# A change to a kernel

A Trainium2 kernel in raw Bass. Each change is traced through the code before it is run; then its result is given, and at the end why.

## The inputs

From the reference program:

~~~python
D_MODEL = 1024
BATCH = 1
SEQ = 512
DEPTH = 1
DEC_BATCH = 8
DEC_SEQ = 1
PAST_LEN = 1024
PAGE_SIZE = 128
POOL_WIDTH = 256
POOL_WINDOWS = (2, 4, 8, 16)
POOL_GROUPS = len(POOL_WINDOWS)
POOL_GROUP_DIM = POOL_WIDTH // POOL_GROUPS
POOL_BUF = max(POOL_WINDOWS) - 1
ATTN_HEADS = 6
HEAD_DIM = 64
ATTN_WIDTH = ATTN_HEADS * HEAD_DIM
DILATED = ((128, 1), (512, 4), (2048, 16))
ATTN_REACH = max(w for w, _ in DILATED)
ATTN_BLOCK = 128
CONV_WIDTH = D_MODEL - POOL_WIDTH - ATTN_WIDTH
CONV_KERNEL = 31
CONV_BUF = CONV_KERNEL - 1
MIX_WIDTH = POOL_WIDTH + ATTN_WIDTH + CONV_WIDTH
IN_PROJ_WIDTH = POOL_WIDTH + 3 * ATTN_WIDTH + 2 * CONV_WIDTH
N_EXPERTS = 32
TOP_K = 4
D_EXPERT = D_MODEL
SWIGLU_ALPHA = 1.702
SWIGLU_LIMIT = 7.0
MOE_BLOCK = 128
DEEPNORM_ALPHA = (2 * DEPTH) ** 0.25
DEEPNORM_BETA = (8 * DEPTH) ** -0.25
LN_EPS = 1e-5
kernel_name = "hymba_pool_dilated_conformer_moe_step"
~~~

The reference program's inputs, by name, type and shape:

~~~text
x_prompt: float32 [1, 512, 1024]
x_sample: float32 [8, 1, 1024]
state_pool: float32 [1, 8, 15, 256]
state_conv: float32 [1, 8, 30, 384]
cache_attn_k: float32 [1, 8, 1024, 6, 64]
cache_attn_v: float32 [1, 8, 1024, 6, 64]
w_in: float32 [1, 1024, 2176]
pool_w: float32 [1, 4, 64, 64]
pool_scale: float32 [1, 256]
conv_w: float32 [1, 31, 384]
conv_b: float32 [1, 384]
conv_ln_g: float32 [1, 384]
conv_ln_b: float32 [1, 384]
w_o: float32 [1, 1024, 1024]
ln1_g: float32 [1, 1024]
ln1_b: float32 [1, 1024]
router_w: float32 [1, 1024, 32]
router_b: float32 [1, 32]
expert_w_in: float32 [1, 32, 1024, 2048]
expert_b_in: float32 [1, 32, 2048]
expert_w_out: float32 [1, 32, 1024, 1024]
expert_b_out: float32 [1, 32, 1024]
ln2_g: float32 [1, 1024]
ln2_b: float32 [1, 1024]
~~~

## The kernel

This version passes the check below. Parts that the changes do not touch are left out, as marked.

~~~python
import math
from contextlib import ExitStack
import numpy as np
import concourse.bass as bass
from concourse import mybir
F32 = mybir.dt.float32
BF16 = mybir.dt.bfloat16
F16 = mybir.dt.float16
I32 = mybir.dt.int32
U32 = mybir.dt.uint32
ALU = mybir.AluOpType
ACT = mybir.ActivationFunctionType
AX = mybir.AxisListType
P = 128
D = 1024
KT = D // P
SEQ = 512
NS = 8
R = SEQ + NS
HALF = R // 2
NT = SEQ // P
# ... lines 22 to 51 left out
LAST_TILES = (4, 0, 1, 2, 3)
# ... lines 53 to 127 left out
SCORED_AT, PROBS_AT, VALUES_AT, SUMS_AT, WO4_AT, TURN4_AT, LOGITS4_AT, RANK4_AT = 0, 4, 6, 8, 10, 13, 15, 18
PART_AT = (3, 5, 9, 13, 14, 17, 19, 22)
REST_AT = 25
WO_ORDER = (0, 1, 5, 6, 7, 2, 3, 4)
NPART = 5
def attention_steps():
    steps = []
    for n in range(NSTEPS + 5):
        if n >= 5 and (n - 5) % (2 * NT) == 2 * NT - 1:
            steps.append(f"pv{(n - 5) // (2 * NT)}")
        steps += [name for name, at in (("scored", SCORED_AT), ("probs", PROBS_AT), ("sa", VALUES_AT), ("sy", SUMS_AT), ("wo4", WO4_AT),
                                        ("x4", TURN4_AT), ("l4", LOGITS4_AT), ("r4", RANK4_AT)) if at == n]
        steps += [f"part{c}" for c in range(2 * NT) if PART_AT[c] == n]
    return steps
STEPS = FIRST_STEPS + attention_steps() + [f"wo{i}" for i in range(NT)]
STEP = {name: i for i, name in enumerate(STEPS)}
def slots():
    at = {name: [("pair", i % 2)] for i, name in enumerate(FIRST_STEPS)}
    for i in range(NH // 2):
        at[f"pv{i}"] = [("pair", 0)]
    half = 0
    for name in STEPS[len(FIRST_STEPS):]:
        if name in ("wo4", "sa"):
            at[name] = [("half", 0), ("half", 1)]
        elif name[:2] not in ("pv", "wo"):
            at[name] = [("half", half)]
            half = 1 - half
    for i in range(NT):
        at[f"wo{i}"] = [("pair", 1 - i % 2)]
    used, table = {}, {}
    for name in STEPS:
        table[name] = [(b, used.get(b, 0)) for b in at[name]]
        for b in at[name]:
            used[b] = used.get(b, 0) + 1
    return table, used
SLOTS, USED = slots()
class Chain:
    def __init__(self, eng, sem, base=0):
        self.eng, self.sem, self.base, self.n = eng, sem, base, 0
    def mark(self, ins):
        self.n += 1
        ins.then_inc(self.sem, 1)
        return self.n
    def wait(self, n=None):
        self.eng.wait_ge(self.sem, self.base + (self.n if n is None else n))
    def do(self, ins):
        self.mark(ins)
        self.wait()
def layer(nc, xT, x_prompt, x_sample, pool_prefix, conv_prefix, state_pool, state_conv, cache_k, cache_v,
          w_in, pool_w, chan, w_o, ln1_g, ln1_b, router_w, router_b, e_in, e_brow, e_out, e_bout,
          ln2_g, ln2_b, consts, lists0, pbias,
          y_prompt, y_sample, p_pool, p_conv, p_k, p_v, s_pool, s_conv, s_k, s_v):
    x1_dram = nc.dram_tensor("x1_rows", [R, D], F32).ap()
    acc_dram = nc.dram_tensor("acc_rows", [R, D], F32).ap()
    q_dram = nc.dram_tensor("sample_queries", [NS, ATTW], F32).ap()
    lists_dram = nc.dram_tensor("list_rows", [GS, NE * MAXQ, 2], F32).ap()
    with ExitStack() as outer:
        def keep(name, shape, dt=F32):
            return outer.enter_context(nc.sbuf_tensor(name, shape, dt))
        def sem(name):
            return outer.enter_context(nc.semaphore(name))
        ring = keep("ring", [P, UNITS, 2048])
        cst = keep("cst", [P, NCONST])
        lists = keep("lists", [P, NE * MAXQ, 2])
        brow = keep("brow", [P, NQ, 2, QC], BF16)
        drow = keep("drow", [P, D], BF16)
        jobs = keep("jobs", [1, 6, NJT], I32)
        count = keep("job_count", [1, 1], I32)
        def C(name, rows=P):
# ... lines 197 to 202 stand in the diff
            src = e_in[bass.ds(e, 1), j] if j < KT else e_out[bass.ds(e, 1), j - KT]
            eng.dma_start(ring[:, j], src.rearrange("o p n -> p (o n)")).then_inc(unit_in[j], 16)
        first_block(nc, locals())
        moe_block(nc, locals())
def first_block(nc, o):
    xT, x_prompt, x_sample, w_in, w_o, cache_k, cache_v, state_pool, state_conv = (
        o[k] for k in "xT x_prompt x_sample w_in w_o cache_k cache_v state_pool state_conv".split())
    ring, lists, lists_in, more_lists_in, jobs, count, brow, drow, C, load_unit = (
        o[k] for k in "ring lists lists_in more_lists_in jobs count brow drow C load_unit".split())
    x1_dram, acc_dram, lists_dram, q_dram = o["x1_dram"], o["acc_dram"], o["lists_dram"], o["q_dram"]
    flat = ring[:, :, :].rearrange("p c n -> p (c n)")
    win = flat[:, 0:KT * PROJ]
    ATTN_IN = POOLW + 3 * ATTW
    wtile = win.rearrange("p (t k n) -> p t k n", k=KT, n=P)
    def tiles_of(lo, hi):
        first = (lo - ATTN_IN) // P if lo >= ATTN_IN else (2 * CONVW + lo) // P
        return slice(first, first + (hi - lo) // P)
    pb = flat[:, 0:NH * SEQ].rearrange("p (h q) -> p h q", h=NH)
    sc0 = NH * SEQ
    sc = flat[:, sc0:sc0 + 2 * SEQ].rearrange("p (u q) -> p u q", u=2)
    pr = flat[:, sc0 + 2 * SEQ:sc0 + 5 * SEQ].rearrange("p (u q) -> p u q", u=3)
    pt0 = sc0 + 5 * SEQ
    assert pt0 <= KT * 2 * CONVW
    pt = flat[:, pt0:pt0 + 2 * NT * SEQ].rearrange("p (u j q) -> p u j q", u=2, j=NT)
    wo0 = pt0 + 2 * NT * SEQ
    hole = KT * PROJ
    def wo(k):
        at = hole if k == NPART - 1 else wo0 + (k if k < NPART - 1 else k - 1) * D
        return flat[:, at:at + D]
    kc0 = 6 * 4096 - NS * 2 * ATTW
    assert wo0 + (KT - 1) * D <= hole and hole + D <= kc0
    kc = flat[:, kc0:].rearrange("p (b t f) -> p b t f", b=NS, t=2)
    vc = kc
    with ExitStack() as ctx:
        def sb(name, shape, dt=F32):
            return ctx.enter_context(nc.sbuf_tensor(name, shape, dt))
        def bsem(name):
            return ctx.enter_context(nc.semaphore(name))
        xt = sb("xt", [P, KT, R])
        late = xt[:, :, :].rearrange("p k r -> p (k r)")
        l1g, l1b = late[:, 0:D], late[:, D:2 * D]
        x1t = late[:, 2 * D:4 * D].rearrange("p (u k r) -> p u k r", u=2, k=KT)
        mix = sb("mix", [P, KT, R])
        scr = mix[:, 2:4, :]
        scr2 = mix[:, 4:6, :]
        prod = mix[:, 2:4, :].rearrange("p a r -> p (a r)")[:, 0:2 * ATTW].rearrange("p (t f) -> p t f", t=2)
        up = sb("up", [P, 2, PBUF + R])
        qkv = sb("qkv", [P, 6 * R + 2 * FF])
        qT = qkv[:, 0:3 * R].rearrange("p (i r) -> p i r", i=3)
        kT = qkv[:, 3 * R:6 * R].rearrange("p (i r) -> p i r", i=3)
        v = qkv[:, 6 * R:6 * R + (NT + 1) * ATTW].rearrange("p (i f) -> p i f", f=ATTW)
        btok = qkv[:, 6 * R:]
        conv = sb("conv", [P, 3 * R + 3 * (CBUF + R) + 3 * R])
        sig = conv[:, 0:3 * R].rearrange("p (i r) -> p i r", i=3)
        u = conv[:, 3 * R:6 * R + 3 * CBUF].rearrange("p (i r) -> p i r", i=3)
        cy = conv[:, 6 * R + 3 * CBUF:9 * R + 3 * CBUF].rearrange("p (i r) -> p i r", i=3)
        rst = u[:, 0, 0:R]
        x1 = conv[:, 0:NT * D].rearrange("p (u n) -> p u n", u=NT)
        qb = flat[:, pt0:pt0 + NS * ATTW].rearrange("p (s f) -> p s f", s=NS)
        ktok = sb("ktok", [P, 2, ATTW])
        row8 = sb("row8", [NS, D])
        ksam, qsam = row8[:, 0:ATTW], row8[:, ATTW:2 * ATTW]
        x1t4 = late[:, 3 * D:3 * D + KT * NS].rearrange("p (k r) -> p k r", k=KT)
        chan = sb("chan_sb", [P, NCHAN])
        pw = sb("pw", [P, 2, P])
        ppre = sb("ppre", [P, 2, NS, PBUF])
        cpre = sb("cpre", [P, 3, NS, CBUF])
        rw = sb("rw", [P, KT, NE])
        rb = sb("rb", [1, NE])
# ... lines 272 to 344 left out
        s_exp = bsem("sample_exp")
        s_neg = bsem("sample_negmax")
        s_prob = bsem("sample_prob")
        qk_done = bsem("qk_done")
        s_max = bsem("row_max")
        exp_done = bsem("exp_done")
        s_recip = bsem("row_recip")
        normed = bsem("normed")
        tr_done = bsem("tr_done")
        pt_done = bsem("pt_done")
        pv_even = bsem("pv_even")
        x1_ready = bsem("x1_ready")
        x1_sent = bsem("x1_sent")
        q_sent = bsem("sample_queries_sent")
        heads_kept = bsem("sample_heads_kept")
        probs_zero = bsem("sample_probs_zero")
        bf_ready = bsem("bf16_constants_ready")
        x1T_done = bsem("x1T_done")
        x1T_ready = bsem("x1T_ready")
        lg_done = bsem("lg_done")
        top_neg = bsem("top_neg")
        top_exp = bsem("top_exp")
        m_ready = bsem("members_ready")
        rank_done = bsem("rank_done")
        counted = bsem("counted")
        ranks_read = bsem("ranks_read")
        split = bsem("bias_split_steps")
        brow_ready = bsem("brow_ready")
        placed_in_lists = bsem("placed_in_lists")
        listed = bsem("listed")
        placed_ready = bsem("placed_ready")
        ordered = bsem("counts_in_order")
        fields_ready = bsem("fields_ready")
        fields_turned = bsem("fields_turned")
        dve = bsem("dve_chain")
        act = bsem("act_chain")
        pool = bsem("pool_chain")
        def stepped(eng, name):
            eng.wait_ge(pe_step, STEP[name] + 1)
        def freed(name, n=0):
            kind, i = SLOTS[name][n][0]
            return pair_free[i] if kind == "pair" else half_free[i]
        def emptied(eng, name):
            for n, (_, nth) in enumerate(SLOTS[name]):
                eng.wait_ge(freed(name, n), nth + 1)
        def rows(i):
            return P if i < NT else NS
        def halves(ap):
            return ap.rearrange("p (h r) -> p h r", h=2)
        block = ctx.enter_context(nc.Block())
        @block.sync
        def _(sp):
            def proj_cols(name, lo, hi):
                sp.dma_start(wtile[:, tiles_of(lo, hi)], w_in[:, lo // P:hi // P]).then_inc(ld[name], 16)
            c0 = POOLW + 3 * ATTW
            sp.dma_start(xt[:, :, 0:HALF], xT[:, :, 0:HALF]).then_inc(ld["xt"], 16)
            proj_cols("gate0", c0 + CONVW, c0 + CONVW + P)
            sp.dma_start(xt[:, :, HALF:], xT[:, :, HALF:]).then_inc(ld["xt2"], 16)
            proj_cols("a0", c0, c0 + P)
            sp.dma_start(chan[:, :], o["chan"]).then_inc(ld["chan"], 16)
            for i in (1, 2):
                proj_cols(f"gate{i}", c0 + CONVW + i * P, c0 + CONVW + (i + 1) * P)
                proj_cols(f"a{i}", c0 + i * P, c0 + (i + 1) * P)
            proj_cols("pool", 0, POOLW)
            proj_cols("k", POOLW + ATTW, POOLW + 2 * ATTW)
            proj_cols("q", POOLW, POOLW + ATTW)
            proj_cols("v", POOLW + 2 * ATTW, POOLW + 3 * ATTW)
            for lo, hi, t, step in ((0, P, 0, 1), (0, 96, 1, 4), (96, P, 1, 16)):
                first = {1: PAST - P, 4: 512, 16: 0}[step]
# ... lines 414 to 419 stand in the diff
            keep_p, keep_c = PBUF, CBUF
            sp.dma_start(o["p_pool"][0, 0], st[0:keep_p, 0:POOLW]).then_inc(stored, 16)
            sp.dma_start(o["s_pool"][0, :, keep_p - 1], st[keep_p:keep_p + NS, 0:POOLW]).then_inc(stored, 16)
            sp.dma_start(o["p_conv"][0, 0], st[0:keep_c, POOLW:]).then_inc(stored, 16)
            sp.dma_start(o["s_conv"][0, :, keep_c - 1], st[keep_c:keep_c + NS, POOLW:]).then_inc(stored, 16)
            emptied(sp, "qs")
            sp.dma_start(q_dram, qsam).then_inc(q_sent, 16)
            sp.wait_ge(q_sent, 16)
            sp.dma_start(qb, q_dram.unsqueeze(0).broadcast_to([P, NS, ATTW])).then_inc(ld["qb"], 16)
            sp.dma_start(flat[:, wo0:wo0 + (NPART - 1) * D].rearrange("p (k n) -> p k n", n=D), w_o[:, 0:NPART - 1]).then_inc(ld["wo"], 16)
            sp.dma_start(wo(NPART - 1), w_o[:, NPART - 1]).then_inc(ld["wo"], 16)
            emptied(sp, "ks")
            sp.dma_start(o["s_k"][0, :, 0].rearrange("b h d -> b (h d)"), ksam).then_inc(k_stored[0], 16)
            def store_v(i):
                emptied(sp, f"v{i}")
                sp.dma_start(o["p_v"][0, 0, i * P:(i + 1) * P].rearrange("r h d -> r (h d)"), v[:, i]
                             ).then_inc(stored, 16)
            def store_k(i):
                emptied(sp, f"kt{i}")
                sp.dma_start(o["p_k"][0, 0, i * P:(i + 1) * P].rearrange("r h d -> r (h d)"), ktok[:, i % 2]
                             ).then_inc(k_stored[i % 2], 16)
            for i in range(NT):
                store_v(i)
                store_k(i)
                if i == 0:
                    sp.wait_ge(conv_out, 1)
                    sp.dma_start(x1, x_prompt[0].rearrange("(i p) n -> p i n", p=P)).then_inc(ld["xr"], 16)
            emptied(sp, f"v{NT}")
            sp.dma_start(o["s_v"][0, :, 0].rearrange("b h d -> b (h d)"), v[0:NS, NT]).then_inc(stored, 16)
            stepped(sp, f"v{NT}")
            sp.wait_ge(scored, 1)
            for lo, hi, t, step in ((0, P, 0, 1), (0, 96, 1, 4), (96, P, 1, 16)):
                first = {1: PAST - P, 4: 512, 16: 0}[step]
                sp.dma_start(vc[lo:hi, :, t, :],
                             cache_v[:, first:first + step * (hi - lo):step, :].rearrange("b p f -> p b f")
                             ).then_inc(ld["vc"], 16)
            sp.dma_start(flat[:, wo0 + (NPART - 1) * D:wo0 + (KT - 1) * D].rearrange("p (k n) -> p k n", n=D), w_o[:, NPART:]
                         ).then_inc(ld["wo2"], 16)
            sp.dma_start(l1g, o["ln1_g"].partition_broadcast(P)).then_inc(ld["l1"], 16)
            sp.dma_start(l1b, o["ln1_b"].partition_broadcast(P)).then_inc(ld["l1"], 16)
            sp.wait_ge(sn_done, 1)
            sp.wait_ge(k_stored[0], 48)
            sp.dma_start(row8[:, :], x_sample[:, 0]).then_inc(ld["xr4"], 16)
            stepped(sp, "sa")
            for j in range(9, UNITS):
                load_unit(sp, 0, j)
            sp.wait_ge(qk_done, nsteps)
            for part in range(3):
                sp.dma_start(qkv[part * NE:(part + 1) * NE, 0:D], o["e_bout"][0]).then_inc(ld["bout"], 16)
            stepped(sp, "pv2")
            sp.wait_ge(exp_done, nsteps)
            sp.wait_ge(normed, nsteps)
            for j in range(4):
                load_unit(sp, 0, j)
            stepped(sp, f"wo{NT - 1}")
            for j in range(4, 9):
                load_unit(sp, 0, j)
            sp.wait_ge(stored, 16 * (NT + 1 + 4))
            sp.wait_ge(copied, 48)
            sp.wait_ge(k_stored[1], 32)
            sp.wait_ge(listed, 16 * TOPK * (NT + 1))
            for c in (0, 2):
                sp.dma_start(lists[c * GS:(c + 1) * GS, 0:NE * JG], lists_dram[:, 0:NE * JG]).then_inc(lists_in, 16)
            for c in range(NQ):
                sp.dma_start(lists[c * GS:(c + 1) * GS, NE * JG:], lists_dram[:, NE * JG:]).then_inc(more_lists_in, 16)
        @block.gpsimd
        def _(gp):
            ch = Chain(gp, pool)
            nc.gpsimd.memset(u[:, :, 0:CBUF], 0.0).then_inc(zeroed, 1)
# ... lines 489 to 514 left out
            def list_rows(i, nth):
# ... lines 516 to 518 left out
                for k in range(TOPK):
                    nc.gpsimd.indirect_dma_start(
                        out=lists_dram.rearrange("s q c -> (s q) c"),
                        out_offset=bass.IndirectOffsetOnAxis(ap=spots[0:rows(i), i, k:k + 1], axis=0),
                        in_=pairs[0:rows(i), i, k], in_offset=None,
# ... lines 524 to 550 left out
        def _(a):
            def small_load(name, dst, src):
                a.dma_start(dst, src).then_inc(ld[name], 16)
# ... lines 554 to 563 left out
            def evac(name, dst, src, scale=1.0, func=ACT.Copy):
                stepped(a, name)
                nc.scalar.activation(dst, src, func, scale=scale).then_inc(freed(name), 1)
            for i in range(3):
                evac(f"gate{i}", halves(sig[:, i]), bank(f"gate{i}")[:, :, 0:HALF], func=ACT.Sigmoid)
            def evac_v(i):
                evac(f"v{i}", v[0:rows(i), i], bank(f"v{i}")[0:rows(i), 0, 0:ATTW])
# ... lines 571 to 616 left out
            def ln1_root(i, nth):
                a.wait_ge(var_ready, nth)
                nc.scalar.activation(mv[0:rows(i), 3:4], mv[0:rows(i), 1:2], ACT.Sqrt).then_inc(rstd_ready, 1)
            def x1_store(i, nth):
                a.wait_ge(x1_ready, nth)
                src = x1[:, i] if i < NT else row8[:, :]
                a.dma_start(x1_dram[i * P:i * P + rows(i)], src).then_inc(x1_sent, 16)
                a.dma_start(acc_dram[i * P:i * P + rows(i)], src).then_inc(x1_sent, 16)
            def top_exps(i, nth):
                m = rows(i)
# ... lines 627 to 688 left out
        def _(pe):
            def begin(name):
                for n, (_, nth) in enumerate(SLOTS[name]):
# ... lines 692 to 753 left out
            def project_v(i):
                b = begin(f"v{i}")
                for k in range(KT):
                    mm = nc.tensor.matmul(b[0:rows(i), 0, 0:ATTW], xt[:, k, i * P:i * P + rows(i)],
# ... lines 758 to 844 left out
            def router_logits(dst, xT_of, x_wait):
                nc.tensor.matmul(dst, C("ones", 1)[:, 0:dst.shape[0]], rb[:, :], start=True, stop=False)
                for k in range(KT):
                    x_wait(k)
                    mm = nc.tensor.matmul(dst, xT_of(k), rw[:, k], start=False, stop=k == KT - 1)
# ... lines 850 to 958 left out
            for j in range(NT + 1):
                mm = nc.tensor.matmul(bS[0][:, (NT + 2) * NE:(NT + 3) * NE], trib[0:rows(j), 1], memb[0:rows(j), j],
                                      start=j == 0, stop=j == NT)
            for j in range(NT + 1):
                mm = nc.tensor.matmul(bS[0][0:NE, (NT + 3) * NE:(NT + 3) * NE + 1], memb[0:rows(j), j],
                                      trib[0:rows(j), 1, 0:1], start=j == 0, stop=j == NT)
# ... lines 965 to 975 left out
        def _(d):
# ... lines 977 to 1023 left out
            def double(lo, i, src, dst, w):
                p = slice(lo, P)
                ch.mark(V.tensor_tensor(dst[p, i, w:SEQ], src[p, i, w:SEQ], src[p, i, 0:SEQ - w], ALU.add))
                ch.do(V.tensor_copy(dst[p, i, 0:w], src[p, i, 0:w]))
# ... lines 1028 to 1107 left out
            def moments1(i):
                m = rows(i)
# ... lines 1110 to 1115 left out
            def normal1(i, nth):
                m = rows(i)
# ... lines 1118 to 1151 left out
            def choose_experts(i, nth, logits):
                m = rows(i)
# ... lines 1154 to 1164 left out
            def weigh(i, nth):
                m = rows(i)
# ... lines 1167 to 1169 left out
            def place_in_lists(i, nth, ranks):
                m = rows(i)
# ... lines 1172 to 1308 left out
                choose_experts(i, i + 2, bS[0][:, 0:NE])
            def listed_after(i):
                weigh(i, i + 2)
                d.wait_ge(rank_done, i + 1)
                place_in_lists(i, i + 2, bS[1][:, i * NE:(i + 1) * NE])
            ln1(0)
            ln1(1)
            ln1(2)
            route(0)
            ln1(3)
            listed_after(0)
            for i in range(1, NT):
                route(i)
                listed_after(i)
            d.wait_ge(counted, 1)
            job_table()
            job_rows()
            ch.wait()
def moe_block(nc, o):
    ring, lists, lists_in, more_lists_in, brow, drow, jobs, count, C, sem, load_unit, unit_in = (
        o[k] for k in "ring lists lists_in more_lists_in brow drow jobs count C sem load_unit unit_in".split())
    x1_dram, acc_dram = o["x1_dram"], o["acc_dram"]
    x1_quarters = x1_dram.rearrange("r (c n) -> (r c) n", n=QC)
    with ExitStack() as ctx:
        def sb(name, shape, dt=F32):
            return ctx.enter_context(nc.sbuf_tensor(name, shape, dt))
        def bsem(name):
            return ctx.enter_context(nc.semaphore(name))
        xq = sb("xq", [P, 2, JG, QC])
        xgT = sb("xgT", [P, JG, KT, GS])
        hid = sb("hid", [P, JG, FT, GS])
        y = sb("y", [P, 2, 2, D])
        gg = sb("gg", [P, JG, QC])
        uu = sb("uu", [P, JG, QC])
        ss = sb("ss", [P, JG, QC])
        chosen = sb("chosen", [P, GS], BF16)
        chosen_down = sb("chosen_down", [P, GS], BF16)
        idx4 = sb("idx4", [P, AHEAD, JG], I32)
        gate4 = sb("gate4", [P, AHEAD, JG])
        row4 = sb("row4", [P, AHEAD, JG], I32)
        l2g = sb("l2g", [P, D])
        l2b = sb("l2b", [P, D])
        fin = sb("fin", [P, NT + 1, D])
        zeros = sb("zeros", [P, 1], BF16)
        bn2 = sb("bn2", [P, 2, 2, 6])
        mv2 = sb("mv2", [P, NT + 1, 5])
        pu = ctx.enter_context(nc.psum_tensor("pu", [P, JG, 2, QC], F32))
        rest = ctx.enter_context(nc.psum_tensor("rest", [P, 3, 512], F32))
        flat = rest[:, :, :].rearrange("p b n -> p (b n)")
        py = flat[:, 0:JG * QC].rearrange("p (j n) -> p j n", n=QC)
        up_done = bsem("up_done")
        down_done = bsem("down_done")
        pu_read = bsem("pu_read")
        g_ready = bsem("gate_in_sbuf")
        sig_done = bsem("sigmoid_done")
        h_ready = bsem("hidden_ready")
        hid_ready = bsem("hidden_turned")
        chosen_ready = bsem("chosen_ready")
        chosen_down_ready = bsem("chosen_down_ready")
        named = bsem("named")
        gathered = bsem("gathered")
        turned = bsem("rows_turned")
        y_done = bsem("y_done")
        y_free = bsem("y_free")
        scattered = bsem("scattered")
        gathers = bsem("gathers_begun")
        xq_zero = bsem("xq_zero")
        xq_half_zero = bsem("xq_half_zero")
        ln2_in = bsem("ln2_in")
# ... lines 1378 to 1389 stand in the diff
            return P if i < NT else NS
        def load_sums(eng, i):
            eng.dma_start(fin[0:rows(i), i], acc_dram[i * P:i * P + rows(i)]).then_inc(acc_in[i], 16)
        def job_count(eng):
            return eng.value_load(count[0:1, 0:1], min_val=NE, max_val=MAXJ)
        block = ctx.enter_context(nc.Block())
        @block.sync
        def _(sp):
            def expert_of(b):
                return sp.value_load(jobs[0:1, 3, bass.ds(b, 1)], min_val=0, max_val=NE - 1)
            first = expert_of(1)
            for k in range(KT):
                sp.wait_ge(up_done, k + 1)
                load_unit(sp, first, k)
            sp.dma_start(l2g[:, :], o["ln2_g"].partition_broadcast(P)).then_inc(ln2_in, 16)
            sp.dma_start(l2b[:, :], o["ln2_b"].partition_broadcast(P)).then_inc(ln2_in, 16)
            last = job_count(sp)
            with sp.Fori(1, MAXJ) as u:
                with sp.If(u + 1 < last):
                    e = expert_of(u + 1)
                    for k in range(KT):
                        sp.wait_ge(up_done, KT * u + k + 1)
                        load_unit(sp, e, k)
                with sp.Else():
                    sp.nop()
                with sp.If(u < last):
                    e = expert_of(u)
                    for q in range(FT // 2):
                        sp.wait_ge(down_done, FT // 2 * u + q + 1)
                        load_unit(sp, e, KT + q)
                with sp.Else():
                    sp.nop()
# ... lines 1422 to 1435 stand in the diff
                return gp.value_load(jobs[0:1, 5, b], min_val=0, max_val=JG)
            def before(b):
                return gp.value_load(jobs[0:1, 4, b], min_val=1, max_val=JG * MAXJ)
            def each_group(groups, f, j=0):
                f(j)
                if j + 1 < JG:
                    with gp.If(groups > j + 1):
                        each_group(groups, f, j + 1)
            def gather(u, groups):
                def rows_of(j):
                    nc.gpsimd.indirect_dma_start(
                        out=xq[:, u % 2, j], out_offset=None, in_=x1_quarters,
                        in_offset=bass.IndirectOffsetOnAxis(ap=idx4[:, u % AHEAD, j:j + 1], axis=0),
                        bounds_check=NQ * R - 1, oob_is_err=False).then_inc(gathered, 16)
                each_group(groups, rows_of)
            def scatter(u, groups):
                def rows_of(j):
                    at = slice(j % NQ * GS, j % NQ * GS + GS)
                    nc.gpsimd.indirect_dma_start(
                        out=acc_dram, out_offset=bass.IndirectOffsetOnAxis(ap=row4[0:GS, u % AHEAD, j:j + 1], axis=0),
                        in_=y[at, u % 2, j // NQ], in_offset=None, compute_op=ALU.add,
                        bounds_check=R - 1, oob_is_err=False).then_inc(scattered, 16)
                each_group(groups, rows_of)
            gp.sem_inc(y_free, 3)
            for u in range(4):
                size = size_of(slice(u, u + 1))
                gp.wait_ge(named, u + 1)
                if u == 0:
                    gp.wait_ge(xq_zero, 1)
                if u == 1:
                    nc.gpsimd.memset(xq[:, 1], 0.0).then_inc(xq_half_zero, 1)
                    gp.wait_ge(xq_half_zero, 1)
                if u >= 1:
                    done = before(slice(u, u + 1))
                    gp.wait_ge(gathered, 16 * done)
                    gp.sem_inc(gathers, 1)
                if u >= 2:
                    gp.wait_ge(turned, u - 1)
                gather(u, size)
            size = size_of(slice(0, 1))
            gp.wait_ge(y_done, 3)
            scatter(0, size)
            last = job_count(gp)
            with gp.Fori(0, -(-MAXJ // AHEAD)) as t:
                def place(i):
                    u = AHEAD * t + i
                    with gp.If(u < last):
                        with gp.If(u + 3 < last):
                            done, size = before(bass.ds(u + 3, 1)), size_of(bass.ds(u + 3, 1))
                            gp.wait_ge(named, u + 4)
                            gp.wait_ge(gathered, 16 * done)
                            gp.wait_ge(turned, u + 2)
                            gp.sem_inc(gathers, 1)
                            gather(i + 3, size)
                        done, size = before(bass.ds(u, 1)), size_of(bass.ds(u, 1))
                        gp.wait_ge(scattered, 16 * done)
                        gp.sem_inc(y_free, 1)
                        gp.wait_ge(y_done, u + 3)
                        gp.sem_inc(gathers, 1)
                        scatter(i, size)
                        if i < AHEAD:
                            place(i + 1)
                place(1)
            done = before(bass.ds(last, 1))
# ... lines 1500 to 1509 stand in the diff
                return slice(c * GS, (c + 1) * GS)
            def each_group(groups, f, j=0):
                if j + 1 < JG:
                    with pe.If(groups > j + 1):
                        each_group(groups, f, j + 1)
                return f(j)
            def up(groups, step):
                def bias(j):
                    for c in range(NQ):
                        nc.tensor.matmul(pu[quarter(c), j], chosen[:, :], brow[:, c],
                                         start=True, stop=False, skip_group_check=True)
                def unit(k, j):
                    w = ring[:, k].rearrange("p (a n) -> p a n", a=2)
                    for c in range(NQ):
                        mm = nc.tensor.matmul(pu[quarter(c), j], xgT[:, j, k], w[:, :, c * QC:(c + 1) * QC],
                                              start=False, stop=k == KT - 1, skip_group_check=True)
                    return mm
                each_group(groups, bias)
                for k in range(KT):
                    pe.wait_ge(unit_in[k], 16 * step)
                    each_group(groups, lambda j: unit(k, j)).then_inc(up_done, 1)
            def down(groups, step):
                def unit(q, j):
                    w = ring[:, KT + q].rearrange("p (f n) -> p f n", f=2)
                    for f in range(2):
                        for c in range(NQ):
                            mm = nc.tensor.matmul(py[quarter(c), j], hid[:, j, 2 * q + f],
                                                  w[:, f, c * QC:(c + 1) * QC],
                                                  start=False, stop=q == FT // 2 - 1 and f == 1, skip_group_check=True)
                    return mm
                for b in range(3):
                    nc.tensor.matmul(rest[:, b, 0:1], brow[:, 0, 0, 0:P], zeros[:, :],
                                     start=True, stop=False, skip_group_check=True)
                pe.wait_ge(chosen_down_ready, step)
                def bias(j):
                    for c in range(NQ):
                        nc.tensor.matmul(py[quarter(c), j], chosen_down[:, :], drow[:, c * QC:(c + 1) * QC],
                                         start=False, stop=False, skip_group_check=True)
                each_group(groups, bias)
                for q in range(FT // 2):
                    pe.wait_ge(unit_in[KT + q], 16 * step - 16)
                    each_group(groups, lambda j: unit(q, j)).then_inc(down_done, 1)
            last = job_count(pe)
            with pe.Fori(0, NWORD) as w:
                word = pe.value_load(jobs[0:1, 0, bass.ds(w, 1)], min_val=0, max_val=8 ** 4 - 1)
                with pe.Fori(0, 3) as i:
                    step = 3 * w + i + 1
                    sizes = word >> (3 * i)
                    with pe.If(step <= last):
                        pe.wait_ge(turned, step)
                        pe.wait_ge(chosen_ready, step)
                        pe.wait_ge(pu_read, step)
                        up((sizes >> 3) & 7, step)
                    with pe.Else():
                        pe.nop()
                    with pe.If(step > 1):
                        with pe.If(step <= last + 1):
                            pe.wait_ge(hid_ready, step)
                            pe.wait_ge(y_done, step)
                            down(sizes & 7, step)
                        with pe.Else():
                            pe.nop()
                    with pe.Else():
                        pe.nop()
        @block.scalar
        def _(a):
            def sigmoid(u):
                a.wait_ge(g_ready, u + 1)
                nc.scalar.activation(ss[:, :, :], gg[:, :, :], ACT.Sigmoid, scale=SW_ALPHA).then_inc(sig_done, 1)
# ... lines 1579 to 1610 left out
            def ln2_root(n):
                i = LAST_TILES[n]
                a.wait_ge(var2, n + 1)
                nc.scalar.activation(mv2[0:rows(i), i, 3:4], mv2[0:rows(i), i, 1:2], ACT.Sqrt).then_inc(rstd2, 1)
            for n in range(NT + 2):
                if n <= NT:
                    ln2_root(n)
                if n >= 1:
                    i = LAST_TILES[n - 1]
                    m = rows(i)
                    a.wait_ge(shift2, n)
                    nc.scalar.activation(fin[0:m, i], fin[0:m, i], ACT.Identity, bias=mv2[0:m, i, 4:5],
                                         scale=mv2[0:m, i, 2:3]).then_inc(normed2, 1)
        @block.vector
        def _(d):
# ... lines 1626 to 1641 left out
            d.sem_inc(hid_ready, 1)
            d.sem_inc(chosen_down_ready, 1)
            d.sem_inc(pu_read, 1)
            d.sem_inc(down_done, FT // 2)
            ch.mark(V.memset(zeros[:, :], 0.0))
            d.wait_ge(lists_in, 16 * NQ)
            name_rows(ch, 0, 0)
            choose(0)
            ch.mark(V.memset(pu[:, :, :, :], 0.0))
            ch.mark(V.memset(py, 0.0))
            d.wait_ge(more_lists_in, 16 * NQ)
            for u in (1, 2):
                name_rows(ch, u, d.value_load(jobs[0:1, 2, u:u + 1], min_val=0, max_val=NE * MAXN - 1))
            turn_rows(0, through(slice(1, 2)))
            ch.wait()
            base, per_job = ch.n, 3
            last = job_count(d)
            with d.Fori(0, MAXJ // 2) as t:
                for half in range(2):
                    u = 2 * t + half
                    with d.If(u < last):
                        at = Chain(d, dve, base + per_job * u)
                        packed = d.value_load(jobs[0:1, 1, bass.ds(u, 1)], min_val=0, max_val=NE * NE * MAXN - 1)
                        e = (packed >> 7) & (NE - 1)
                        here = d.value_load(jobs[0:1, 3, bass.ds(u, 1)], min_val=0, max_val=NE - 1)
                        groups = through(bass.ds(u + 2, 1))
                        d.wait_ge(up_done, KT * u + KT)
                        V.tensor_scalar(gg[:, :, :], pu[:, :, 0], SW_LIMIT, None, ALU.min).then_inc(g_ready, 1)
                        d.wait_ge(hid_ready, u + 1)
                        V.tensor_scalar(uu[:, :, :], pu[:, :, 1], SW_LIMIT, -SW_LIMIT, ALU.min, ALU.max
                                        ).then_inc(pu_read, 1)
                        choose(e)
                        turn_rows(1 - half, groups)
                        d.wait_ge(y_free, u + 1)
                        name_rows(at, u + 3, packed & (NE * MAXN - 1))
                        d.wait_ge(pu_read, u + 2)
                        d.wait_ge(g_ready, u + 1)
                        at.do(V.scalar_tensor_tensor(uu[:, :, :], uu[:, :, :], 1.0, gg[:, :, :], ALU.add, ALU.mult))
                        d.wait_ge(sig_done, u + 1)
                        V.tensor_tensor(uu[:, :, :], uu[:, :, :], ss[:, :, :], ALU.mult).then_inc(h_ready, 1)
                        d.wait_ge(h_ready, u + 1)
                        d.wait_ge(down_done, FT // 2 * u + FT // 2)
                        V.tensor_copy(chosen_down[:, :], C("id32")[:, bass.ds(here, 1)].broadcast_to([P, GS])
                                      ).then_inc(chosen_down_ready, 1)
                        V.transpose(hid[:, :, :, :].rearrange("p j f s -> p (j f s)"),
                                    uu[:, :, :].rearrange("p j n -> p (j n)")).then_inc(hid_ready, 1)
                        assert at.n == per_job, at.n
                    with d.Else():
                        d.nop()
            fc = Chain(d, sem("ln2_chain"))
            d.wait_ge(ln2_in, 32)
            def moments(n):
                i = LAST_TILES[n]
                m = rows(i)
                d.wait_ge(acc_in[i], 16)
                for h in range(2):
                    fc.mark(V.bn_stats(bn2[0:m, n % 2, h], fin[0:m, i, h * 512:(h + 1) * 512]))
                fc.wait()
                fc.do(V.bn_aggr(mv2[0:m, i, 0:2], bn2[0:m, n % 2].rearrange("p h s -> p (h s)")))
                V.tensor_scalar(mv2[0:m, i, 1:2], mv2[0:m, i, 1:2], EPS / ALPHA_N ** 2, None, ALU.add).then_inc(var2, 1)
            def shift(n):
                i = LAST_TILES[n]
                m = rows(i)
                d.wait_ge(rstd2, n + 1)
                fc.do(V.reciprocal(mv2[0:m, i, 2:3], mv2[0:m, i, 3:4]))
                V.scalar_tensor_tensor(mv2[0:m, i, 4:5], mv2[0:m, i, 0:1], -1.0, mv2[0:m, i, 2:3], ALU.mult, ALU.mult
                                       ).then_inc(shift2, 1)
            def scale(n):
                i = LAST_TILES[n]
# ... lines 1711 to 1716 stand in the diff
                if 1 <= n <= NT + 1:
# ... lines 1718 to 1726 stand in the diff
    g = {k: np.asarray(a) for k, a in inputs.items()}
    def tiles(a, n):
        return np.ascontiguousarray(np.swapaxes(a.reshape(n, P, *a.shape[1:]), 0, 1))
    x = np.concatenate([g["x_prompt"][0], g["x_sample"][:, 0]], 0)
    blocks = np.zeros((P, 2, P), np.float32)
    for i in range(2 * 2):
        lo = (i % 2) * HD
        blocks[lo:lo + HD, i // 2, lo:lo + HD] = g["pool_w"][0, i]
    per_channel = [tiles(g["conv_w"][0].T, 3).reshape(P, -1)] + [
        tiles(g[k][0], n) for k, n in (("conv_b", 3), ("conv_ln_g", 3), ("conv_ln_b", 3), ("pool_scale", 2))]
    return {
        "xT": tiles(x.T, KT),
        "x_prompt": g["x_prompt"], "x_sample": g["x_sample"],
        "pool_prefix": tiles(np.transpose(g["state_pool"][0], (2, 0, 1)), 2),
        "conv_prefix": tiles(np.transpose(g["state_conv"][0], (2, 0, 1)), 3),
        "state_pool": g["state_pool"], "state_conv": g["state_conv"],
        "cache_k": g["cache_attn_k"].reshape(NS, PAST, ATTW), "cache_v": g["cache_attn_v"].reshape(NS, PAST, ATTW),
        "w_in": tiles(g["w_in"][0], KT).reshape(P, KT, PROJ // P, P).swapaxes(1, 2), "pool_w": blocks, "chan": np.concatenate(per_channel, 1), "w_o": tiles(g["w_o"][0], KT)[:, list(WO_ORDER)],
        "ln1_g": g["ln1_g"][0], "ln1_b": g["ln1_b"][0],
        "router_w": tiles(g["router_w"][0], KT), "router_b": g["router_b"],
        "e_in": np.ascontiguousarray(np.swapaxes(g["expert_w_in"][0].reshape(NE, NQ, KT, GS, 2 * FF), 1, 2)
                                     ).reshape(NE, KT, P, 2 * FF), "e_brow": g["expert_b_in"][0],
        "e_out": np.ascontiguousarray(np.transpose(g["expert_w_out"][0].reshape(NE, NQ, FT // 2, 2, GS, D),
                                                   (0, 2, 1, 4, 3, 5))).reshape(NE, FT // 2, P, 2 * D),
        "e_bout": g["expert_b_out"],
        "ln2_g": g["ln2_g"][0], "ln2_b": g["ln2_b"][0],
        "consts": constants(), "lists0": empty_lists(), "pbias": prompt_bias(),
    }
def kernel(**inputs):
    import concourse.bacc as bacc
    from concourse.bass_utils import run_bass_kernel_spmd
    nc = bacc.Bacc("TRN2", target_bir_lowering=False, num_devices=1)
    arrays, args = {}, []
    for name, a in lay_out(inputs).items():
        a = np.ascontiguousarray(a)
        arrays[f"in_{name}"] = a
        args.append(nc.dram_tensor(f"in_{name}", a.shape, mybir.dt.from_np(a.dtype), kind="ExternalInput").ap())
    for i, shape in enumerate(_OUTS):
        args.append(nc.dram_tensor(f"out_{i}", shape, F32, kind="ExternalOutput").ap())
    layer(nc, *args)
    r = run_bass_kernel_spmd(nc, [arrays], core_ids=[0])
    return tuple(r.results[0][f"out_{i}"] for i in range(len(_OUTS)))
~~~

## The check

Each version is built for the chip and then run in the instruction-level simulator with its race detector on. The run must end, and the outputs must be finite and agree with the reference within bounds. A version can fail by a data race, a semaphore race, a deadlock, NaN or inf, wrong values, a read of memory that it has not written, or a refusal by the build. The simulator fills memory that was never written with NaN and refuses most reads of bytes that still belong to an earlier tile.

## Change 1, to the kernel above

~~~diff
--- before.py
+++ after.py
@@ -197,6 +197,7 @@
             lo, hi = CONST[name]
             return cst[0:rows, lo:hi]
         unit_in = [sem(f"unit_in{u}") for u in range(UNITS)]
+        beta_in_y = sem("beta_in_y")
         lists_in = sem("lists_in")
         more_lists_in = sem("more_lists_in")
         def load_unit(eng, e, j):
@@ -414,6 +415,8 @@
                 sp.dma_start(kc[lo:hi, :, t, :],
                              cache_k[:, first:first + step * (hi - lo):step, :].rearrange("b p f -> p b f")
                              ).then_inc(ld["kc"], 16)
+            sp.dma_start(o["y_prompt"][0, 0:2 * P], o["ln2_b"].partition_broadcast(2 * P)).then_inc(o["beta_in_y"], 16)
+            sp.dma_start(o["y_sample"][:, 0], o["ln2_b"].partition_broadcast(NS)).then_inc(o["beta_in_y"], 16)
             stepped(sp, "a2")
             sp.dma_start(pb, o["pbias"]).then_inc(ld["pb"], 16)
             emptied(sp, "states")
@@ -1378,12 +1381,12 @@
         sums_done = bsem("sums_done")
         acc_in = [bsem(f"acc_in{i}") for i in range(NT + 1)]
         scaled2 = bsem("scaled2")
+        beta_added = bsem("beta_added")
+        y_added = bsem("y_added")
         shift2 = bsem("ln2_shift_ready")
         normed2 = bsem("ln2_normed")
         var2 = bsem("ln2_var_ready")
         rstd2 = bsem("ln2_rstd_ready")
-        y_ready = bsem("y_ready")
-        last_ready = bsem("last_tile_ready")
         y_out = bsem("y_out")
         dve = bsem("dve_chain2")
         def rows(i):
@@ -1422,14 +1425,11 @@
             sp.wait_ge(sums_done, 1)
             for i in LAST_TILES:
                 load_sums(sp, i)
-            for n, i in enumerate(LAST_TILES):
-                if n < NT:
-                    sp.wait_ge(y_ready, n + 1)
-                else:
-                    sp.wait_ge(last_ready, 1)
-                dst = o["y_prompt"][0, i * P:(i + 1) * P] if i < NT else o["y_sample"][:, 0]
-                sp.dma_start(dst, fin[0:rows(i), i]).then_inc(y_out, 16)
-            sp.wait_ge(y_out, 16 * (NT + 1))
+            for n, i in enumerate(LAST_TILES[3:]):
+                sp.wait_ge(beta_added, n + 1)
+                sp.dma_start(o["y_prompt"][0, i * P:(i + 1) * P], fin[:, i]).then_inc(y_out, 16)
+            sp.wait_ge(y_out, 32)
+            sp.wait_ge(y_added, 48)
         @block.gpsimd
         def _(gp):
             def size_of(b):
@@ -1500,10 +1500,11 @@
             gp.wait_ge(gathered, 16 * done)
             gp.wait_ge(scattered, 16 * done)
             gp.sem_inc(sums_done, 1)
-            for n, i in enumerate(LAST_TILES[:-1]):
-                m = rows(i)
+            gp.wait_ge(o["beta_in_y"], 32)
+            for n, i in enumerate(LAST_TILES[0:3]):
                 gp.wait_ge(scaled2, n + 1)
-                nc.gpsimd.tensor_tensor(fin[0:m, i], fin[0:m, i], l2b[0:m], ALU.add).then_inc(y_ready, 1)
+                dst = o["y_prompt"][0, i * P:(i + 1) * P] if i < NT else o["y_sample"][:, 0]
+                gp.dma_start(dst, fin[0:rows(i), i], accum_op=ALU.add).then_inc(y_added, 16)
         @block.tensor
         def _(pe):
             def quarter(c):
@@ -1711,6 +1712,9 @@
                 m = rows(i)
                 d.wait_ge(normed2, n + 1)
                 V.tensor_tensor(fin[0:m, i], fin[0:m, i], l2g[0:m], ALU.mult).then_inc(scaled2, 1)
+                if n >= 3:
+                    d.wait_ge(scaled2, n + 1)
+                    V.tensor_tensor(fin[0:m, i], fin[0:m, i], l2b[0:m], ALU.add).then_inc(beta_added, 1)
             for n in range(NT + 3):
                 if n <= NT:
                     moments(n)
@@ -1718,9 +1722,6 @@
                     shift(n - 1)
                 if n >= 2:
                     scale(n - 2)
-            i = LAST_TILES[NT]
-            d.wait_ge(scaled2, NT + 1)
-            V.tensor_tensor(fin[0:rows(i), i], fin[0:rows(i), i], l2b[0:rows(i)], ALU.add).then_inc(last_ready, 1)
 _OUTS = [(1, SEQ, D), (NS, 1, D), (1, 1, PBUF, POOLW), (1, 1, CBUF, CONVW), (1, 1, SEQ, NH, HD), (1, 1, SEQ, NH, HD),
          (1, NS, PBUF, POOLW), (1, NS, CBUF, CONVW), (1, NS, 1, NH, HD), (1, NS, 1, NH, HD)]
 def lay_out(inputs):
~~~

### Trace

1. Inventory, in diff order.
 - Hunk 1: adds outer semaphore `beta_in_y` in `layer`.
 - Hunk 2: two SP DMAs in `first_block`, from `ln2_b` to `y_prompt` rows 0..255 and to `y_sample` (8 rows), each adding 16.
 - Hunk 3: adds `beta_added` and `y_added`, removes `y_ready` and `last_ready`.
 - Hunk 4: the SP tail now stores only `LAST_TILES[3:]` and waits `y_out` 32 and `y_added` 48.
 - Hunk 5: gpsimd loses its `tensor_tensor` adds, waits `beta_in_y` 32, and issues three accumulating DMAs from `fin` to the outputs.
 - Hunk 6: DVE adds `l2b` inside `scale(n)` for n >= 3, incrementing `beta_added`.
 - Hunk 7: the separate last-tile add and its wait `scaled2 >= NT + 1` are removed.

2. Names. `beta_in_y = sem("beta_in_y")` is assigned in `layer` before `first_block(nc, locals())` and `moe_block(nc, locals())`, so `o["beta_in_y"]` resolves in both. `y_prompt`, `y_sample` and `ln2_b` are parameters of `layer` and are in the same dictionary. The semaphore comes from `outer`, so it outlives the first block; it is not released while its DMAs are in flight.

3. Tile coverage. `LAST_TILES = (4, 0, 1, 2, 3)`. `[0:3]` is 4, 0, 1: tile 4 is `y_sample`, and tiles 0 and 1 are `y_prompt` rows 0..127 and 128..255. The preload covers `0:2 * P`, which is 0..255, plus all 8 sample rows. `[3:]` is 2 and 3, rows 256..383 and 384..511, which are stored plainly. Every output row gets exactly one full result, and no plain store overwrites a preload.

4. Preload shapes. `o["y_prompt"][0, 0:256]` is [256, 1024]; `ln2_b` is [1024], broadcast over 256 rows with a zero source step. The destination names each element once, and a source may repeat. Both ends are DRAM, so does 256 break the limit of 128 partitions? That limit belongs to SBUF and PSUM operands; this copy has neither. The helper's own bound on its count is not printed. The second copy is [8, 1024] on both sides. Neither copy casts, so SP is a legal issuer. By the Trainium skill's DMA page, HWDGE supplies the remaining increments even where fewer than 16 engines take part, so each copy ends at 16. With 256 rows over 16 engines, the descriptor counts are far below 65,535.

5. Does the preload race with the accumulation? The writer is SP, early in block one. The reader-modifier is gpsimd, after `gp.wait_ge(o["beta_in_y"], 32)`. The only increments are 16 + 16 = 32, so the wait needs both copies complete, and no partial mix can satisfy it. SP issued both before its moe work, and nothing in them waits on gpsimd. The ordering does not lean on the block boundary or on queue order.

6. Legality of the accumulating DMA. `gp.dma_start(dst, fin[0:rows(i), i], accum_op=ALU.add)` is issued from gpsimd. The Trainium skill's DMA page allows accumulate during DMA only on SWDGE, which this is. `fin` is F32 from `sb("fin", [P, NT + 1, D])`, and the outputs are declared F32, so no cast is involved. For i = 4 the shapes are [8, 1024] both sides; for i = 0 and 1 they are [128, 1024]. The existing scatter uses keyword `compute_op` on the indirect form; the plain form's keyword is not shown, which leaves a small unverified point and no evidence of a fault.

7. Another access of the same bytes during an accumulate would lose writes. The three destinations are disjoint (sample rows, rows 0..127, rows 128..255), and the plain stores go to rows 256..511. No duplicate destination exists within one DMA, and nothing else reads the outputs on chip.

8. Source readiness on gpsimd. n = 0 waits `scaled2 >= 1`, n = 1 waits 2, n = 2 waits 3. DVE increments `scaled2` once per `scale(n)` on the completed multiply, in order n = 0..4, for tiles 4, 0, 1, 2, 3. At value 1, tile 4 is multiplied; at 3, tile 1 is. After its multiply, does DVE touch those tiles again? The new add is under `if n >= 3`, so it touches only tiles 2 and 3. The DMA reads of tiles 4, 0 and 1 meet no later write.

9. DVE loop, `range(NT + 3)`, n = 0..6. n = 0 runs `moments(0)`; n = 2 runs `moments(2)`, `shift(1)`, `scale(0)`; n = 5 runs `shift(4)`, `scale(3)`; n = 6 runs `scale(4)`. In `scale(3)`: wait `normed2 >= 4`, multiply tile 2 to make `scaled2` 4, wait `scaled2 >= 4`, add, `beta_added` 1. In `scale(4)`: `scaled2` 5, wait 5, add tile 3, `beta_added` 2. The in-place read after write is fenced by a semaphore on completion, not merely by queue order.

10. Does the DVE add see `l2b`? `d.wait_ge(ln2_in, 32)` precedes `moments`, and two loads into `l2g` and `l2b` give 32. The operands for tiles 2 and 3 are both [128, 1024] in SBUF starting at partition 0, so the quadrant condition cannot arise. The removed gpsimd read of `l2b` takes no needed protection with it.

11. SP tail. n = 0, i = 2 waits `beta_added >= 1`; n = 1, i = 3 waits 2: the matching tiles. `y_out` reaches 32 and `y_added` reaches 3 * 16 = 48. Both final waits demand every increment, so no output is left in flight. Neither removed semaphore is used by any printed line after the change.

12. Cycle check. SP waits `sums_done` from gpsimd, and gpsimd increments it before waiting `beta_in_y`. SP then loads `fin`; DVE waits `acc_in`; ACT waits `var2` and `shift2`; DVE waits `rstd2` and `normed2`. ACT's order is unchanged, and the new DVE wait is on its own earlier increment. gpsimd waits on DVE, and SP waits on both only at the end. `fc` receives no new mark, so its count is untouched.

13. Values. The accumulated rows hold beta + normalized * gamma, the same fp32 sum as before with its operands swapped. The destination held beta before the add, so no unwritten DRAM enters the sum. Semaphore totals: one more outer and a net zero in the moe block; the complete first-block list is left out, so the total cannot be formed, and the growth is one.

14. Forecast. No fault follows from the printed lines. The riskiest access is the accumulate onto the preloaded output rows, closed by `gp.wait_ge(o["beta_in_y"], 32)` together with `gp.wait_ge(scaled2, n + 1)`; completion is closed by `sp.wait_ge(y_added, 48)`. What doubt remains sits in the builder's acceptance of the 256-row broadcast and the keyword. The version is expected to pass.

Verdict before the run: it passes the check (chance of passing: 88 in 100).

### Result

The version passed the check.

## Why change 1 passed

A near version failed with a semaphore race:

~~~text
SemaphoreRace: SP (I-2555) increments semaphore 235:y_out from 48 to 64 and is not ordered after Pool (I-5603)'s wait for it >= 48, which can be met by Pool (I-3735) (incremented it to 16), Pool (I-3737) (incremented it to 32), Pool (I-3739) (incremented it to 48) and also by Pool (I-3737) (incremented it to 32), Pool (I-3739) (incremented it to 48) and this update: on hardware the wait may pass after either.
~~~

From that version to this one:

~~~diff
--- before.py
+++ after.py
@@ -1383,4 +1383,5 @@
         scaled2 = bsem("scaled2")
         beta_added = bsem("beta_added")
+        y_added = bsem("y_added")
         shift2 = bsem("ln2_shift_ready")
         normed2 = bsem("ln2_normed")
@@ -1428,5 +1429,6 @@
                 sp.wait_ge(beta_added, n + 1)
                 sp.dma_start(o["y_prompt"][0, i * P:(i + 1) * P], fin[:, i]).then_inc(y_out, 16)
-            sp.wait_ge(y_out, 16 * (NT + 1))
+            sp.wait_ge(y_out, 32)
+            sp.wait_ge(y_added, 48)
         @block.gpsimd
         def _(gp):
@@ -1503,5 +1505,5 @@
                 gp.wait_ge(scaled2, n + 1)
                 dst = o["y_prompt"][0, i * P:(i + 1) * P] if i < NT else o["y_sample"][:, 0]
-                gp.dma_start(dst, fin[0:rows(i), i], accum_op=ALU.add).then_inc(y_out, 16)
+                gp.dma_start(dst, fin[0:rows(i), i], accum_op=ALU.add).then_inc(y_added, 16)
         @block.tensor
         def _(pe):
~~~

The tail now has two producers: SP's stores of tiles 2 and 3, and Pool's accumulating DMAs for tiles 4, 0 and 1. The easiest break was their completion count. Here SP's stores increment only `y_out` and Pool's DMAs only `y_added`. The waits `sp.wait_ge(y_out, 32)` and `sp.wait_ge(y_added, 48)` each demand every increment: 2 × 16 and 3 × 16.

The near version put all five DMAs on `y_out`. SP's own wait for 80 needed all of them, but the message names a Pool wait for `>= 48`. Pool's I-3735, I-3737 and I-3739 could meet it, and so could two of them plus SP's I-2555. That Pool wait stands in no printed line; likely it is emitted for Pool's own DMAs. The rule, that different sets of increments must not be able to meet one wait, comes from the message. The Trainium skill's DMA page supports it: two DMAs in flight on one semaphore can fill each other's count. What a chip does with either version is not run.

The preload is a separate risk. `gp.wait_ge(o["beta_in_y"], 32)` demands both beta copies before any accumulate, and `gp.wait_ge(scaled2, n + 1)` covers the source tile.

The trace in hindsight. The forecast was right. Steps 5, 8 and 11 carry it. Step 11 counts 32 and 48 correctly but never says that separate semaphores for SP and Pool are what keep the counts unambiguous, so the real risk is only partly closed.

Step 12 is false in "SP waits on both only at the end". SP waits for Pool's `sums_done` before `load_sums`, and for DVE's `beta_added` at 1 and 2 before its two stores. No cycle follows from the corrected order.

Two doubts of steps 4 and 6 are settled for the build and simulator: the 256-row broadcast and the `accum_op` keyword are accepted. Step 13 rightly forms no semaphore total, since the first block's list is left out; its growth of one agrees with the diff.

To carry over. When output DMAs are split between SP and Pool, check that each engine's DMAs increment their own semaphore. A final wait for the full sum does not protect another wait for a partial count on a shared one.
